# Last down projection and final norm moved to a token-major tail: PE-turned tiles, a swapped-operand last block, new final scaling and output layout

A Trainium2 kernel in raw Bass, reviewed for correctness before it was run.

## The reference

~~~python
import math
import jax, jax.numpy as jnp
from jax import lax
import numpy as np
D_MODEL = 2048
BATCH = 1
SEQ = 256
DEPTH = 2
N_A = DEPTH // 2
N_B = DEPTH - N_A
POOL_WINDOWS = (2, 4, 8, 16)
N_POOL_GROUPS = len(POOL_WINDOWS)
POOL_GROUP = D_MODEL // N_POOL_GROUPS
N_HEADS = 16
QK_NOPE_DIM = 128
QK_ROPE_DIM = 64
QK_DIM = QK_NOPE_DIM + QK_ROPE_DIM
V_DIM = 128
Q_LORA_RANK = 512
KV_LORA_RANK = 512
ROPE_BASE = 10000.0
ATTN_SCALE = 1.0 / math.sqrt(QK_DIM)
Q_BLOCK = 128
FFN_MULT = 256
D_FF = ((8 * D_MODEL + 3 * FFN_MULT - 1) // (3 * FFN_MULT)) * FFN_MULT
NORM_EPS = 1e-6
POS_OFFSET_MAX = 4096
kernel_name = "yoco_pool_mla_hybrid"
def rms_norm(x, g):
    xf = x.astype(jnp.float32)
    y = xf * lax.rsqrt(jnp.mean(xf * xf, axis=-1, keepdims=True) + NORM_EPS)
    return (y * g.astype(jnp.float32)).astype(x.dtype)
def swiglu(h, w_gate, w_up, w_down):
    return (jax.nn.silu(h @ w_gate) * (h @ w_up)) @ w_down
def rope_tables(positions):
    half = QK_ROPE_DIM // 2
    inv_freq = ROPE_BASE ** (-jnp.arange(half, dtype=jnp.float32) / half)
    ang = positions.astype(jnp.float32)[..., None] * inv_freq
    return jnp.cos(ang), jnp.sin(ang)
def apply_rope(x, cos, sin):
    half = QK_ROPE_DIM // 2
    xf = x.astype(jnp.float32)
    x1, x2 = xf[..., :half], xf[..., half:]
    out = jnp.concatenate([x1 * cos - x2 * sin, x2 * cos + x1 * sin], axis=-1)
    return out.astype(x.dtype)
def multiscale_pool_mixer(h, pool_w, pool_scale):
    S = h.shape[1]
    hf = h.astype(jnp.float32)
    cs = jnp.cumsum(hf, axis=1)
    t = jnp.arange(S)
    outs = []
    for g, w in enumerate(POOL_WINDOWS):
        sl = slice(g * POOL_GROUP, (g + 1) * POOL_GROUP)
        c = cs[..., sl]
        c_prev = jnp.pad(c, ((0, 0), (w, 0), (0, 0)))[:, :S]
        count = jnp.minimum(t + 1, w).astype(jnp.float32)[None, :, None]
        diff = (c - c_prev) / count - hf[..., sl]
        outs.append(jnp.einsum('bsc,cd->bsd', diff.astype(h.dtype), pool_w[g]))
    return jnp.concatenate(outs, axis=-1) * pool_scale
def shared_mla_kv(h, w_kv_a, kv_latent_norm, w_kv_b, cos, sin):
    B, S, _ = h.shape
    kv = h @ w_kv_a
    c_kv = rms_norm(kv[..., :KV_LORA_RANK], kv_latent_norm)
    k_pe = apply_rope(kv[..., KV_LORA_RANK:], cos, sin)
    kv_up = (c_kv @ w_kv_b).reshape(B, S, N_HEADS, QK_NOPE_DIM + V_DIM)
    return kv_up[..., :QK_NOPE_DIM], k_pe, kv_up[..., QK_NOPE_DIM:]
def causal_mla_attention(q_nope, q_pe, k_nope, k_pe, v):
    S = q_nope.shape[1]
    outs = []
    for i in range(S // Q_BLOCK):
        s0, e = i * Q_BLOCK, (i + 1) * Q_BLOCK
        sc = (jnp.einsum('bqhd,bkhd->bhqk', q_nope[:, s0:e], k_nope[:, :e])
              + jnp.einsum('bqhr,bkr->bhqk', q_pe[:, s0:e], k_pe[:, :e]))
        sc = sc.astype(jnp.float32) * ATTN_SCALE
        mask = jnp.arange(e)[None, :] <= (s0 + jnp.arange(Q_BLOCK))[:, None]
        sc = jnp.where(mask, sc, -jnp.inf)
        p = jax.nn.softmax(sc, axis=-1).astype(v.dtype)
        outs.append(jnp.einsum('bhqk,bkhd->bqhd', p, v[:, :e]))
    return jnp.concatenate(outs, axis=1)
def mla_layer_mixer(h, w_q_a, q_latent_norm, w_q_b, w_o, k_nope, k_pe, v, cos, sin):
    B, S, _ = h.shape
    q = (rms_norm(h @ w_q_a, q_latent_norm) @ w_q_b).reshape(B, S, N_HEADS, QK_DIM)
    q_nope = q[..., :QK_NOPE_DIM]
    q_pe = apply_rope(q[..., QK_NOPE_DIM:], cos[:, :, None, :], sin[:, :, None, :])
    o = causal_mla_attention(q_nope, q_pe, k_nope, k_pe, v)
    return o.reshape(B, S, N_HEADS * V_DIM) @ w_o
def setup_inputs(seed: int = 0) -> dict:
    key = jax.random.key(seed)
    ks = jax.random.split(key, 24)
    f32 = jnp.float32
    def dense(k, shape, fan_in):
        return jax.random.normal(k, shape, f32) * (fan_in ** -0.5)
    def gain(k, shape):
        return 1.0 + 0.05 * jax.random.normal(k, shape, f32)
    x = jax.random.normal(ks[0], (BATCH, SEQ, D_MODEL), f32)
    positions = (jax.random.randint(ks[1], (BATCH, 1), 0, POS_OFFSET_MAX, dtype=jnp.int32)
                 + jnp.arange(SEQ, dtype=jnp.int32)[None, :])
    return {
        "x": x,
        "positions": positions,
        "pool_norm": gain(ks[2], (N_A, D_MODEL)),
        "pool_w": dense(ks[3], (N_A, N_POOL_GROUPS, POOL_GROUP, POOL_GROUP), POOL_GROUP),
        "pool_scale": gain(ks[4], (N_A, D_MODEL)),
        "kv_in_norm": gain(ks[5], (D_MODEL,)),
        "w_kv_a": dense(ks[6], (D_MODEL, KV_LORA_RANK + QK_ROPE_DIM), D_MODEL),
        "kv_latent_norm": gain(ks[7], (KV_LORA_RANK,)),
        "w_kv_b": dense(ks[8], (KV_LORA_RANK, N_HEADS * (QK_NOPE_DIM + V_DIM)), KV_LORA_RANK),
        "attn_norm": gain(ks[9], (N_B, D_MODEL)),
        "w_q_a": dense(ks[10], (N_B, D_MODEL, Q_LORA_RANK), D_MODEL),
        "q_latent_norm": gain(ks[11], (N_B, Q_LORA_RANK)),
        "w_q_b": dense(ks[12], (N_B, Q_LORA_RANK, N_HEADS * QK_DIM), Q_LORA_RANK),
        "w_o": dense(ks[13], (N_B, N_HEADS * V_DIM, D_MODEL), N_HEADS * V_DIM),
        "ffn_norm": gain(ks[14], (DEPTH, D_MODEL)),
        "w_gate": dense(ks[15], (DEPTH, D_MODEL, D_FF), D_MODEL),
        "w_up": dense(ks[16], (DEPTH, D_MODEL, D_FF), D_MODEL),
        "w_down": dense(ks[17], (DEPTH, D_FF, D_MODEL), D_FF),
        "final_norm": gain(ks[18], (D_MODEL,)),
    }
def reference(x, positions, pool_norm, pool_w, pool_scale, kv_in_norm, w_kv_a,
              kv_latent_norm, w_kv_b, attn_norm, w_q_a, q_latent_norm, w_q_b, w_o,
              ffn_norm, w_gate, w_up, w_down, final_norm):
    cos, sin = rope_tables(positions)
    k_nope = k_pe = v = None
    for l in range(DEPTH):
        if l == N_A:
            k_nope, k_pe, v = shared_mla_kv(rms_norm(x, kv_in_norm), w_kv_a,
                                            kv_latent_norm, w_kv_b, cos, sin)
        if l < N_A:
            x = x + multiscale_pool_mixer(rms_norm(x, pool_norm[l]), pool_w[l], pool_scale[l])
        else:
            b = l - N_A
            x = x + mla_layer_mixer(rms_norm(x, attn_norm[b]), w_q_a[b], q_latent_norm[b],
                                    w_q_b[b], w_o[b], k_nope, k_pe, v, cos, sin)
        x = x + swiglu(rms_norm(x, ffn_norm[l]), w_gate[l], w_up[l], w_down[l])
    return rms_norm(x, final_norm)
_drawn_inputs = setup_inputs
def setup_inputs(seed=0):
    import zlib
    import numpy as np
    out = dict(_drawn_inputs(seed))
    spreads = {}
    factors = {'kv_in_norm': 5.579, 'kv_latent_norm': 5.946, 'attn_norm': 8.0, 'q_latent_norm': 8.0}
    for name, (base, spread) in spreads.items():
        noise = np.random.default_rng([zlib.crc32(name.encode()), seed]).standard_normal(out[name].shape)
        drawn = base * np.exp(spread * noise) if base else spread * noise
        out[name] = __import__('jax').numpy.asarray(drawn.astype(out[name].dtype))
    for name, factor in factors.items():
        out[name] = (out[name] * factor).astype(out[name].dtype)
    return out
~~~

## The kernel before

This version passed the check below.

Parts that the change does not touch are left out, as marked.

~~~python
from contextlib import ExitStack
import numpy as np
import concourse.bass as bass
from concourse import mybir
F32 = mybir.dt.float32
F32R = mybir.dt.float32r
I32 = mybir.dt.int32
ALU = mybir.AluOpType
ACT = mybir.ActivationFunctionType
P = 128
SEQ = 256
D_MODEL = 2048
D_FF = 5632
WINDOWS = (2, 4, 8, 16)
HEADS = 16
NOPE, ROPE, V_DIM = 128, 64, 128
LATENT = 512
ATTN_SCALE = 1.0 / float(np.sqrt(NOPE + ROPE))
EPS = 1e-6
DT = D_MODEL // P
LT = LATENT // P
FH = D_FF // P // 2
GROUPS = len(WINDOWS)
GT = DT // GROUPS
PAD = max(WINDOWS)
HG = HEADS // 2
WARM_UP = 10
WEIGHT_SLOTS = 8
SPLIT_SLOTS = 4
TILES = 8
DTILES = FH // 2
Y_VECTOR, Y_GPSIMD = ((0, 2), (2, 4), (4, 8), (8, 11)), ((11, 13), (13, 16))
BODY = WEIGHT_SLOTS
C_IDENT = 0
C_MASK = C_IDENT + P
C_FREQ = C_MASK + 2 * P
C_SIGN = C_FREQ + 1
C_COLS = C_SIGN + 1
SPILL = P + PAD
BAND_IN = SPILL + P
B_FIRST, B_SECOND, B_LOW, B_COLS = 0, SEQ, SEQ + P, SEQ + P + PAD
G_POOL, G_SCALE, G_KV, G_ATTN, G_FFN0, G_FFN1, G_FINAL, G_LKV, G_LQ, G_COLS = (
    0, DT, 2 * DT, 3 * DT, 4 * DT, 5 * DT, 6 * DT, 7 * DT, 7 * DT + LT, 7 * DT + 2 * LT)
def chunk_plan():
    chunks, tiles, c, t = {}, {}, 0, 0
    for name, nc_, nt in (
        ("pool", 2 * GROUPS, DT),
        ("up0", 4 * FH, 2 * FH), ("down0", 2 * DT, DT), ("up1", 4 * FH, 2 * FH), ("down1", 2 * DT, DT),
        ("qa", 2 * LT, LT), ("kva", 2 * LT, LT), ("kpe", 2, 2),
        ("heads", 4 * HG, 8 * HG), ("wo", 2 * DT, DT),
        ("up2", 4 * FH, 2 * FH), ("down2", 2 * DT, DT), ("up3", 4 * FH, 2 * FH), ("down3", 2 * DT, DT),
    ):
        chunks[name], tiles[name] = c, t
        c, t = c + nc_, t + nt
    chunks["end"] = c
    return chunks, tiles
CHUNK, TILE = chunk_plan()
SQUARED = (DT, DT, LT, LT - 2, DT, DT - 1)
def squares_before(k):
    return sum(SQUARED[:k - 1])
def chunk_elems(n):
    for ph in ("down0", "down1", "down2", "down3"):
        if CHUNK[ph] <= n < CHUNK[ph] + 2 * DT:
            return DTILES * P
    if CHUNK["heads"] <= n < CHUNK["wo"] and (n - CHUNK["heads"]) % 4 == 0:
        return TILES * P // 2
    return TILES * P
def made(n):
    return n + 1 - CHUNK["up0"]
def plus(n, i, per):
    return n if i is None else i * per + n
def trunk(nc, xT, positions, consts, bands, gains, pool_w, w_kv_a, w_k_pe, w_q_a, w_kv_k, w_kv_v, w_q_nope, w_q_pe,
          w_o, w_gate, w_up, w_down, out):
    with ExitStack() as ctx:
        def sem(name):
            return ctx.enter_context(nc.semaphore(name))
        def sb(name, shape, dt=F32):
            return ctx.enter_context(nc.sbuf_tensor(name, shape, dt))
        x = sb("x", [P, DT, SEQ])
        raw = sb("raw", [P, WEIGHT_SLOTS, DTILES * P])
        w_hi = sb("w_hi", [P, SPLIT_SLOTS, DTILES * P], F32R)
        w_lo = sb("w_lo", [P, SPLIT_SLOTS, DTILES * P], F32R)
# ... lines 83 to 96 left out
        KB = 1024
# ... lines 98 to 100 left out
        sb("scratch", [P, (9 * KB + 64) // 4])
        def at(name, shape, dt, offset):
            return nc.alloc_sbuf_tensor_at(name, shape, dt, offset=offset)
        xg = at("xg", [P, DT, 2 * SEQ], F32R, region_at)
# ... lines 105 to 119 left out
        k_buf = at("k_buf", [P, 2, 2, 2 * SEQ], F32R, region_at)
        q_buf = at("q_buf", [P, 2, 2, 2 * SEQ], F32R, region_at + 8 * KB)
        v_buf = at("v_buf", [P, 2, 2, 2, 2 * V_DIM], F32R, region_at + 16 * KB)
        qpe_buf = at("qpe_buf", [P, 2, 2 * SEQ], F32R, region_at + 24 * KB)
        kpe_buf = at("kpe_buf", [P, 2, 2 * SEQ], F32R, region_at + 28 * KB)
        heads = at("heads", [P, HEADS, 2 * SEQ], F32R, region_at + 32 * KB)
        prob = at("prob", [P, 2, 3 * P], F32, scratch_at)
        probT = at("probT", [P, 2, 2, 3 * P], F32R, scratch_at + 3 * KB)
        stat = at("stat", [P, 2, 8], F32, scratch_at + 9 * KB)
        y = at("y", [P, DT, SEQ], F32, region_at)
        pos_i = at("pos_i", [P, SEQ], I32, scratch_at + 4 * KB + KB // 2)
        angle = at("angle", [P, SEQ], F32, scratch_at)
        turns = at("turns", [P, SEQ], F32, scratch_at + KB)
        def square_of(t):
            return (cross, sums)[t % 4 // 2][:, t % 2, :]
        def mix_bank(t):
            return t % GT if t < DT - GT else GT + t % GT
        ps = ctx.enter_context(nc.psum_tensor("ps", [P, 8, 512], F32))
        SCORES, HEADS_OUT, STATS = 4, 6, 7
        x_landed = [sem(f"x_landed{q}") for q in range(4)]
        const_landed = sem("const_landed")
        gain_landed = sem("gain_landed")
        landed = [sem(f"landed{s}") for s in range(WEIGHT_SLOTS)]
        hi_ready = sem("hi_ready")
        lo_ready = sem("lo_ready")
        chunks_used = sem("chunks_used")
        evacuated = sem("evacuated")
# ... lines 147 to 188 left out
        max_ready = sem("max_ready")
        exp_ready = sem("exp_ready")
        prob_ready = sem("prob_ready")
        probT_ready = sem("probT_ready")
        probT_hi = sem("probT_hi")
        probT_split = sem("probT_split")
        head_ready = sem("head_ready")
        head_hi = sem("head_hi")
        head_split = sem("head_split")
        last_square = sem("last_square")
        y_gained = sem("y_gained")
        y_done_v = sem("y_done_v")
        y_done_p = sem("y_done_p")
        stored = sem("stored")
        v_step = sem("v_step")
        p_step = sem("p_step")
        block = ctx.enter_context(nc.Block())
        KV, Q = 0, 1
        INIT = 4
        UPS = ("up0", "up1", "up2", "up3")
        DOWNS = ("down0", "down1", "down2", "down3")
        @block.sync
        def _(sp):
            def load(n, src, i=None):
                before = n - WEIGHT_SLOTS
                if before >= CHUNK["up0"]:
                    sp.wait_ge(lo_ready, plus(made(before), i, BODY))
                elif before >= 0:
                    sp.wait_ge(chunks_used, before + 1)
                sp.dma_start(raw[:, n % WEIGHT_SLOTS, 0:chunk_elems(n)], src).then_inc(landed[n % WEIGHT_SLOTS], 16)
            def load_x(q):
                sp.dma_start(x[:, 4 * q:4 * q + 4, :], xT[:, 4 * q:4 * q + 4, :]).then_inc(x_landed[q], 16)
            load_x(0)
            sp.dma_start(gain[:, :, :], gains).then_inc(gain_landed, 16)
            load(0, pool_w[0])
            load_x(1)
# ... lines 225 to 227 left out
            load(2, pool_w[2])
            sp.dma_start(band_in[:, :, :], bands).then_inc(band_landed, 16)
            for c in range(3, 2 * GROUPS):
                load(c, pool_w[c])
            sp.dma_start(const[:, :], consts).then_inc(const_landed, 16)
            sp.dma_start(pos_i[:, :], positions.partition_broadcast(P)).then_inc(pos_landed, 16)
            def ffn(layer, half):
                up, down = UPS[2 * layer + half], DOWNS[2 * layer + half]
# ... lines 236 to 239 left out
                            of_up, part = part, of_up
                        w = w_up if of_up else w_gate
                        row = ((layer * 2 + half) * FH + c // 4) * 2 + part
                        load(CHUNK[up] + c, w[plus(row, i, 4)], i)
                peel = 1 - half
                for b in range(peel):
                    up_body(b)
                with sp.Fori(0, FH // 2 - peel) as i:
                    up_body(peel, i)
                with sp.Fori(0, DT // 4) as i:
                    for c in range(BODY):
                        load(CHUNK[down] + c, w_down[plus((layer * 2 + half) * DT * 2 + c, i, BODY)], i)
            ffn(0, 0)
            ffn(0, 1)
            for c in range(2 * LT):
                load(CHUNK["qa"] + c, w_q_a[c])
            for c in range(2 * LT):
                load(CHUNK["kva"] + c, w_kv_a[c])
            for c in range(2):
                n = CHUNK["kpe"] + c
                sp.wait_ge(lo_ready, made(n - WEIGHT_SLOTS))
                sp.dma_start(raw[:, n % WEIGHT_SLOTS, 0:TILES * ROPE], w_k_pe[c]).then_inc(
                    landed[n % WEIGHT_SLOTS], 16)
            with sp.Fori(0, HG // 2) as i:
                for g in range(2):
                    for c, w in enumerate((w_q_pe, w_q_nope, w_kv_k, w_kv_v)):
                        load(CHUNK["heads"] + 4 * g + c, w[plus(g, i, 2)], i)
            with sp.Fori(0, DT // 4) as i:
                for c in range(BODY):
                    load(CHUNK["wo"] + c, w_o[plus(2 * (c % 4) + c // 4, i, BODY)], i)
            ffn(1, 0)
            ffn(1, 1)
            for done, count, (a, b) in ((y_done_v, 1, Y_VECTOR[0]), (y_done_v, 2, Y_VECTOR[1]),
                                        (y_done_p, 1, Y_GPSIMD[0]), (y_done_v, 3, Y_VECTOR[2]),
                                        (y_done_p, 2, Y_GPSIMD[1]), (y_done_v, 4, Y_VECTOR[3])):
                sp.wait_ge(done, count)
                sp.dma_start(out[:, a:b, :], y[:, a:b, :]).then_inc(stored, 16)
            sp.wait_ge(stored, 16 * (len(Y_VECTOR) + len(Y_GPSIMD)))
        @block.tensor
        def _(pe):
            def product3(n, j, bank, moving, start, stop):
                s = n % SPLIT_SLOTS
                pe.matmul(ps[:, bank, :], w_hi[:, s, j * P:(j + 1) * P], moving, start=start, stop=False)
                return pe.matmul(ps[:, bank, 0:SEQ], w_lo[:, s, j * P:(j + 1) * P], moving[:, 0:SEQ],
                                 start=False, stop=stop)
            def bank_free(t, i=None, per=0):
                if t >= 4:
                    pe.wait_ge(evacuated, plus(t - 3, i, per))
            def long_tile(n, t, operand, kts, i=None, per=0, each=None):
                for c in range(2):
                    pe.wait_ge(lo_ready, plus(made(n + c), i, BODY))
                    if c == 0:
                        bank_free(t, i, per)
                    for j in range(kts):
# ... lines 294 to 296 left out
                        mm = product3(n + c, j, t % 4, operand[:, kt, :], kt == 0, kt == 2 * kts - 1)
                    mm.then_inc(chunks_used, 1)
            def first_tiles(n, t, xg_before, halves=(0, 1)):
                for c in range(4):
                    half, m = c // 2, c % 2
                    if half not in halves:
                        continue
                    pe.wait_ge(lo_ready, made(n + c))
                    if half == 0:
                        if t == TILE["up0"]:
                            pe.wait_ge(evacuated, t + m - 7)
                        else:
                            bank_free(t + m)
# ... lines 310 to 342 left out
            def mix(g):
                pe.wait_ge(z_ready, 2 * g + 2)
                for j in range(GT):
# ... lines 346 to 357 left out
                    pe.matmul(ps[:, bank, P:SEQ], second_lo, band[:, g, B_SECOND:B_SECOND + P], start=False,
                              stop=True).then_inc(mixed, 1)
            pool_product(0, 0)
            pool_product(0, 1)
# ... lines 362 to 372 left out
            def ffn(layer, half, xg_before, stats):
# ... lines 374 to 382 left out
                    else:
                        first_tiles(n0, t0, xg_before)
                    sum_over_partitions(stats)
                    long_tile(n0 + 4, t0 + 2, xg, TILES)
                    long_tile(n0 + 6, t0 + 3, xg, TILES)
                with pe.Fori(0, FH // 2 - peel) as i:
                    for f in range(4):
                        long_tile(n0 + BODY * peel + 2 * f, t0 + 4 * peel + f, xg, TILES, i, 4)
                n0, t0 = CHUNK[DOWNS[p]], TILE[DOWNS[p]]
                long_tile(n0, t0, act, DTILES, each=lambda kt: pe.wait_ge(act_ready, p * FH + kt + 1))
                for d in range(1, 4):
                    long_tile(n0 + 2 * d, t0 + d, act, DTILES)
                with pe.Fori(0, DT // 4 - 1) as i:
                    for d in range(4):
                        long_tile(n0 + BODY + 2 * d, t0 + 4 + d, act, DTILES, i, 4)
            ffn(0, 0, 0, 1)
            ffn(0, 1, None, None)
            for m in range(LT):
                long_tile(CHUNK["qa"] + 2 * m, TILE["qa"] + m, xg, TILES,
                          each=(lambda kt: pe.wait_ge(xg_ready, DT + kt + 1)) if m == 0 else None)
                if m == 0:
                    sum_over_partitions(2)
            for m in range(LT):
                long_tile(CHUNK["kva"] + 2 * m, TILE["kva"] + m, xk, TILES,
                          each=(lambda kt: pe.wait_ge(xg_ready, 2 * DT + kt + 1)) if m == 0 else None)
                if m == 1:
                    sum_over_partitions(3)
            def latent_stats():
                pe.wait_ge(squares_added, squares_before(5))
                pe.wait_ge(root_ready, 4)
                pe.matmul(ps[:, STATS, 0:SEQ], ones[:, :], square_sum[:, :], start=True, stop=False)
                pe.wait_ge(pair_squared, 1)
                pe.matmul(ps[:, STATS, 0:SEQ], ones[:, :], lat_square[:, 0, :], start=False,
                          stop=True).then_inc(stats_summed, 1)
            long_tile(CHUNK["kpe"], TILE["kpe"], xk, TILES, each=lambda kt: latent_stats() if kt == TILES else None)
            def key_part(g, i=None):
                n, t = CHUNK["heads"] + 4 * g + 2, TILE["heads"] + 8 * g + 4
                pe.wait_ge(lo_ready, plus(made(n), i, BODY))
                for m in range(2):
                    bank_free(t + m, i, 16)
                    for kt in range(LT):
                        mm = product3(n, m * LT + kt, (t + m) % 4, latent[:, KV, kt, :], kt == 0, kt == LT - 1)
                mm.then_inc(chunks_used, 1)
            def value_part(g, i=None):
                n, t = CHUNK["heads"] + 4 * g + 3, TILE["heads"] + 8 * g + 6
# ... lines 428 to 511 left out
            def slot(g, i=None):
# ... lines 513 to 520 left out
                if own:
                    query_part(g, i)
                    if g == 0:
                        pe.wait_ge(lat_ready, 2 * LT)
                    key_part(g, i)
                else:
# ... lines 527 to 535 left out
                if g >= 1:
                    head_output(g - 1, 0, i)
                    head_output(g - 1, 1, i)
            pe.wait_ge(lat_ready, LT)
            slot(0)
            slot(1)
# ... lines 542 to 544 left out
            slot(HG)
            wo_part(4, each=lambda kt: pe.wait_ge(head_split, kt // 2 + 1))
            for c in range(5, BODY):
                wo_part(c)
            with pe.Fori(0, DT // 4 - 1) as i:
                for c in range(BODY, 2 * BODY):
                    wo_part(c, i)
            ffn(1, 0, 3 * DT, 5)
            ffn(1, 1, None, None)
            pe.wait_ge(squares_added, squares_before(7))
            pe.wait_ge(root_ready, 6)
            pe.matmul(ps[:, STATS, 0:SEQ], ones[:, :], square_sum[:, :], start=True, stop=False)
            pe.wait_ge(last_square, 1)
            pe.matmul(ps[:, STATS, 0:SEQ], ones[:, :], gate_act[:, :], start=False, stop=True).then_inc(stats_summed, 1)
        @block.scalar
        def _(sc):
            def split(n, i=None):
                if n >= CHUNK["end"]:
                    return
                e = chunk_elems(n)
                src = raw[:, n % WEIGHT_SLOTS, 0:e]
                if CHUNK["kpe"] <= n < CHUNK["kpe"] + 2:
                    src = raw[:, n % WEIGHT_SLOTS, 0:TILES * ROPE].rearrange("p (k o c) -> p k o c", k=TILES, o=1)
                    src = src.broadcast_to([P, TILES, 2, ROPE])
                sc.wait_ge(landed[n % WEIGHT_SLOTS], plus(16 * (n // WEIGHT_SLOTS + 1), i, 16))
                if n >= CHUNK["up0"] + SPLIT_SLOTS:
                    sc.wait_ge(chunks_used, plus(n - SPLIT_SLOTS + 1, i, BODY))
                dst = w_hi[:, n % SPLIT_SLOTS, 0:e]
                if CHUNK["kpe"] <= n < CHUNK["kpe"] + 2:
                    dst = dst.rearrange("p (k o c) -> p k o c", k=TILES, o=2)
                nc.scalar.activation(dst, src, ACT.Copy).then_inc(hi_ready, 1)
            def root_of(k, features):
                sc.wait_ge(stats_summed, k)
                if k >= 2:
                    sc.wait_ge(rstd_ready, k - 1)
                nc.scalar.activation(root[:, :], ps[:, STATS, 0:SEQ], ACT.Sqrt, bias=eps[:, :],
                                     scale=1.0 / features).then_inc(root_ready, 1)
            def gained(t, tile_count, col, dst, i=None, per=0):
                sc.wait_ge(evacuated, plus(tile_count, i, per))
                nc.scalar.activation(dst[:, plus(t, i, per), 0:SEQ], x[:, plus(t, i, per), :], ACT.Identity,
                                     scale=gain[:, plus(col + t, i, per), :]).then_inc(xg_hi, 1)
            sc.wait_ge(init_ready, INIT)
            nc.scalar.activation(stat[:, 0, 7:8], eps[:, :], ACT.Sqrt)
            def pool_gain(q):
                sc.wait_ge(x_landed[q], 16)
                for t in range(GT * q, GT * q + GT):
                    nc.scalar.activation(x_pool[:, t, :], x[:, t, :], ACT.Identity,
                                         scale=gain[:, G_POOL + t, :]).then_inc(pool_gained, 1)
            def quarter_square(q):
                sc.wait_ge(x_landed[q], 16)
# ... lines 595 to 637 left out
            def ffn_tile(p, f, splits, i=None):
                n, t = CHUNK[UPS[p]] + 4 * f, TILE[UPS[p]] + 2 * f
                bank = t % 4
                sc.wait_ge(chunks_used, plus(n + 4, i, BODY))
                nc.scalar.activation(cross[:, :, :], ps[:, bank:bank + 2, SEQ:], ACT.Copy).then_inc(cross_ready, 1)
                splits[0]()
                sc.wait_ge(sums_ready, plus(p * FH + f + 1, i, 2))
                nc.scalar.activation(gate_act[:, :], sums[:, 0, :], ACT.Silu).then_inc(gate_ready, 1)
                splits[1]()
                sc.wait_ge(product_ready, plus(p * FH + f + 1, i, 2))
                nc.scalar.activation(act[:, plus(f, i, 2), 0:SEQ], product[:, :], ACT.Copy).then_inc(act_hi, 1)
                splits[2]()
            def ffn(layer, half, stats):
# ... lines 651 to 658 left out
                    ffn_tile(p, f, (lambda: split(n, i), lambda: split(n + 1, i),
                                    lambda: (split(n + 2, i), split(n + 3, i))), i)
                with sc.Fori(0, FH // 2 - 1) as i:
                    tile(0, i)
                    tile(1, i)
                tile(FH - 2)
                nothing = lambda: None
                ffn_tile(p, FH - 1, (nothing, nothing, lambda: split(n0 + 4 * FH - 1 + SPLIT_SLOTS)))
                n1, t1 = CHUNK[DOWNS[p]], TILE[DOWNS[p]]
                def down(d, i=None):
                    split(n1 + 2 * d + SPLIT_SLOTS, i)
                    if half == 1 and layer == 0:
                        gained(d, t1 + d + 1, G_ATTN, xg, i, 4)
                    if half == 1 and layer == 1:
                        if d == DT - 1:
                            nc.scalar.activation(stat[:, 0, 7:8], eps[:, :], ACT.Sqrt)
                        sc.wait_ge(evacuated, plus(t1 + d + 1, i, 4))
                        if d == DT - 1:
                            nc.scalar.activation(gate_act[:, :], x[:, d, :], ACT.Square).then_inc(last_square, 1)
                        nc.scalar.activation(y[:, plus(d, i, 4), :], x[:, plus(d, i, 4), :], ACT.Identity,
                                             scale=gain[:, plus(G_FINAL + d, i, 4), :]).then_inc(y_gained, 1)
                    split(n1 + 2 * d + 1 + SPLIT_SLOTS, i)
                with sc.Fori(0, DT // 4 - 1) as i:
                    for d in range(4):
                        down(d, i)
                for d in range(DT - 4, DT):
                    down(d)
            ffn(0, 0, 2)
            sc.wait_ge(angle_ready, 1)
            nc.scalar.activation(sin[:, :], angle[:, :], ACT.Sin).then_inc(table_ready, 1)
# ... lines 689 to 694 left out
            def lat_pair(name, m):
                n, t = CHUNK[name] + 2 * m, TILE[name] + m
                sc.wait_ge(chunks_used, n + 4)
                sc.wait_ge(evacuated, t)
                nc.scalar.activation(cross[:, :, :], ps[:, t % 4:t % 4 + 2, SEQ:], ACT.Copy).then_inc(cross_ready, 1)
            def lat_split(which, number, col):
                for t in range(LT):
                    if t % 2 == 0:
                        sc.wait_ge(lat_scaled, 2 * number + t // 2 + 1)
                    nc.scalar.activation(latent[:, which, t, 0:SEQ], lat_raw[:, t, :], ACT.Identity,
                                         scale=gain[:, col + t, :]).then_inc(lat_hi, 1)
            n0 = CHUNK["qa"]
            for w in range(3):
# ... lines 708 to 839 left out
                    d = 4 * (c // BODY) + c % 4
                    gained(d, t1 + d + 1, G_FFN1, xg, i, 4)
            for c in range(4, BODY):
                wo(c)
            with sc.Fori(0, DT // 4 - 1) as i:
                for c in range(BODY, 2 * BODY):
                    wo(c, i)
            ffn(1, 0, 6)
            ffn(1, 1, None)
            root_of(7, D_MODEL)
        @block.vector
        def _(ve):
            steps = [0, None, 0]
            def step(ins):
                steps[0] += 1
                ins.then_inc(v_step, 1)
                ve.wait_ge(v_step, plus(steps[0], steps[1], steps[2]))
            def loop(count, per, body):
                with ve.Fori(0, count) as i:
                    start = steps[0]
# ... lines 860 to 864 left out
            def split(n, i=None):
# ... lines 866 to 869 left out
                if CHUNK["kpe"] <= n < CHUNK["kpe"] + 2:
# ... lines 871 to 873 left out
                    lo = lo.rearrange("p (k o c) -> p k o c", k=TILES, o=2)
                ve.wait_ge(hi_ready, plus(made(n), i, BODY))
                nc.vector.tensor_tensor(lo, src, hi.bitcast(F32), ALU.subtract).then_inc(lo_ready, 1)
            def rstd_of(k):
                ve.wait_ge(root_ready, k)
                nc.vector.reciprocal(rstd[:, :], root[:, :]).then_inc(rstd_ready, 1)
                ve.wait_ge(rstd_ready, k)
            def gained(t, col, dst, number, i=None, per=0):
                ve.wait_ge(xg_hi, plus(number, i, per))
                nc.vector.scalar_tensor_tensor(
# ... lines 884 to 941 left out
            def ffn_tile(p, f, splits, i=None):
# ... lines 943 to 950 left out
                splits[0]()
                ve.wait_ge(gate_ready, plus(p * FH + f + 1, i, 2))
                nc.vector.tensor_tensor(product[:, :], gate_act[:, :], sums[:, 1, :], ALU.mult).then_inc(product_ready, 1)
                splits[1]()
                ve.wait_ge(act_hi, plus(p * FH + f + 1, i, 2))
                nc.vector.tensor_tensor(act[:, plus(f, i, 2), SEQ:], product[:, :],
                                        act[:, plus(f, i, 2), 0:SEQ].bitcast(F32),
                                        ALU.subtract).then_inc(act_ready, 1)
                splits[2]()
            def into_x(t, d, used, i=None, per=0):
                b = t % 4
                xd = x[:, plus(d, i, per), :]
                ve.wait_ge(chunks_used, plus(used, i, BODY))
                step(nc.vector.tensor_tensor(xd, ps[:, b, 0:SEQ], xd, ALU.add))
                nc.vector.tensor_tensor(xd, ps[:, b, SEQ:], xd, ALU.add).then_inc(evacuated, 1)
            def ffn(layer, half, stats, xg_before):
                p = 2 * layer + half
# ... lines 968 to 975 left out
                                    lambda: (split(n + 2, i), split(n + 3, i))), i)
                with ve.Fori(0, FH // 2 - 1) as i:
                    tile(0, i)
                    tile(1, i)
                tile(FH - 2)
                nothing = lambda: None
                ffn_tile(p, FH - 1, (nothing, nothing, lambda: split(n0 + 4 * FH - 1 + SPLIT_SLOTS)))
                crossed[0] += FH
                n1, t1 = CHUNK[DOWNS[p]], TILE[DOWNS[p]]
                def down(d, i=None):
                    split(n1 + 2 * d + SPLIT_SLOTS, i)
                    into_x(t1 + d, d, n1 + 2 * d + 2, i, 4)
                    if half == 1 and layer == 0:
                        gained(d, G_ATTN, xg, xg_before + d + 1, i, 4)
                    split(n1 + 2 * d + 1 + SPLIT_SLOTS, i)
                loop(DT // 4 - 1, 4, lambda i: [down(d, i) for d in range(4)])
                for d in range(DT - 4, DT):
                    down(d)
            ffn(0, 0, 2, None)
# ... lines 995 to 1003 left out
            def lat_add(name, m):
# ... lines 1005 to 1007 left out
                if m > 0:
                    ve.wait_ge(lat_sum, 1 if name == "qa" else 3)
                nc.vector.tensor_tensor(sums[:, :, :], ps[:, t % 4:t % 4 + 2, 0:SEQ], cross[:, :, :],
                                        ALU.add).then_inc(evacuated, 2)
                ve.wait_ge(evacuated, t + 2)
            def lat_scale(m):
                r = rstd[:, :].rearrange("p (o t) -> p o t", o=1).broadcast_to([P, 2, SEQ])
                nc.vector.tensor_tensor(lat_raw[:, m:m + 2, :], sums[:, :, :], r, ALU.mult).then_inc(lat_sum, 1)
            def lat_rstd_of(number):
                ve.wait_ge(root_ready, 4 + number)
                nc.vector.reciprocal(lat_rstd[:, :], root[:, :]).then_inc(rstd_ready, 1)
                ve.wait_ge(rstd_ready, 4 + number)
            def lat_norm(which, number, col, beside=(lambda: None, lambda: None)):
# ... lines 1021 to 1183 left out
                    into_x(t1 + d, d, n1 + c + 1, i, 4)
                split(n1 + c + SPLIT_SLOTS, i)
                if c // 4 % 2:
                    gained(d, G_FFN1, xg, 3 * DT + d + 1, i, 4)
            for c in range(4, BODY):
                wo(c)
            loop(DT // 4 - 1, 4, lambda i: [wo(c, i) for c in range(BODY, 2 * BODY)])
            ffn(1, 0, 6, None)
            ffn(1, 1, None, None)
            rstd_of(7)
            for a, b in Y_VECTOR:
                ve.wait_ge(y_gained, b)
                r = rstd[:, :].rearrange("p (o t) -> p o t", o=1).broadcast_to([P, b - a, SEQ])
                nc.vector.tensor_tensor(y[:, a:b, :], y[:, a:b, :], r, ALU.mult).then_inc(y_done_v, 1)
        @block.gpsimd
        def _(gp):
            steps = [0, None, 0]
            def step(ins):
                steps[0] += 1
                ins.then_inc(p_step, 1)
                gp.wait_ge(p_step, plus(steps[0], steps[1], steps[2]))
            for ap, value in ((ones[:, :], 1.0), (eps[:, :], EPS), (band[:, :, :].bitcast(F32), 0.0),
                              (stat[:, :, :], 0.0)):
                nc.gpsimd.memset(ap, value).then_inc(init_ready, 1)
            gp.wait_ge(init_ready, INIT)
            gp.wait_ge(band_landed, 16)
            nc.gpsimd.tensor_copy(band[:, :, B_FIRST:B_FIRST + SPILL], band_in[:, :, 0:SPILL]).then_inc(band_ready, 1)
            nc.gpsimd.tensor_copy(band[:, :, B_SECOND:B_SECOND + P], band_in[:, :, SPILL:]).then_inc(band_ready, 1)
            gp.wait_ge(band_ready, 2)
            nc.gpsimd.tensor_tensor(band[:, :, B_LOW:B_LOW + PAD], band_in[:, :, 0:PAD],
                                    band[:, :, B_FIRST:B_FIRST + PAD].bitcast(F32), ALU.subtract).then_inc(band_ready, 1)
            def add_square(k, src, d, i=None):
                step(nc.gpsimd.tensor_tensor(square[:, :], src, src, ALU.mult))
                nc.gpsimd.tensor_tensor(square_sum[:, :], square_sum[:, :], square[:, :],
                                        ALU.add).then_inc(squares_added, 1)
                gp.wait_ge(squares_added, plus(squares_before(k) + d + 1, i, 4))
            def start_sum(k):
                gp.wait_ge(stats_summed, k)
                step(nc.gpsimd.memset(square_sum[:, :], 0.0))
            def stream_squares(k, phase):
                start_sum(k)
                def tile(d, i=None):
                    gp.wait_ge(evacuated, plus(TILE[phase] + d + 1, i, 4))
                    add_square(k, x[:, plus(d, i, 4), :], d, i)
                start = steps[0]
# ... lines 1229 to 1252 left out
            latent_squares(3, 0)
            gp.wait_ge(chunks_used, CHUNK["kva"])
            step(nc.gpsimd.memset(kpe_buf[:, :, :].bitcast(F32), 0.0))
            latent_squares(4, 1)
            n = CHUNK["qa"] + 16 + SPLIT_SLOTS
            gp.wait_ge(lo_ready, made(n - 1))
            split(n)
            def rotate(dst, k, i=None):
                gp.wait_ge(rope_swapped, plus(4 * k, i, 8))
                nc.gpsimd.tensor_tensor(dst[:, :], dst[:, :], cos[:, :], ALU.mult)
                step(nc.gpsimd.tensor_tensor(product[:, :], product[:, :], sin[:, :], ALU.mult))
                nc.gpsimd.tensor_tensor(dst[:, :], dst[:, :], product[:, :], ALU.add).then_inc(rope_done, 1)
            def pair_lo(g, part, dst, ready, i):
                gp.wait_ge(pair_hi_ready, plus(2 * g + part, i, 4))
                nc.gpsimd.tensor_tensor(dst[:, g % 2, :, SEQ:], sums[:, :, :], dst[:, g % 2, :, 0:SEQ].bitcast(F32),
                                        ALU.subtract).then_inc(ready, 1)
# ... lines 1269 to 1276 left out
            slot(0)
            slot(1)
            start = steps[0]
            with gp.Fori(0, HG // 2 - 1) as i:
                steps[1:] = [i, 2]
                slot(2, i)
                slot(3, i)
            steps[:] = [start + HG - 2, None, 0]
            stream_squares(5, "wo")
            stream_squares(6, "down3")
            gp.wait_ge(rstd_ready, 7)
            for a, b in Y_GPSIMD:
                gp.wait_ge(y_gained, b)
                r = rstd[:, :].rearrange("p (o t) -> p o t", o=1).broadcast_to([P, b - a, SEQ])
                nc.gpsimd.tensor_tensor(y[:, a:b, :], y[:, a:b, :], r, ALU.mult).then_inc(y_done_p, 1)
def shape_constants():
    c = np.zeros((P, C_COLS), np.float32)
    c[:, C_IDENT:C_IDENT + P] = np.eye(P)
    row, col = np.arange(P)[:, None], np.arange(P)[None, :]
    c[:, C_MASK + P:C_MASK + 2 * P] = np.where(col <= row, 0.0, -1.0e30)
    half = ROPE // 2
    freq = np.float32(10000.0) ** (-np.arange(half, dtype=np.float32) / np.float32(half))
    c[:, C_FREQ] = np.tile(freq, P // half)
    c[:, C_SIGN] = np.tile(np.repeat([-1.0, 1.0], half), P // ROPE)
# ... lines 1301 to 1313 left out
def kernel(**inputs):
# ... lines 1315 to 1334 left out
        "w_q_a": by_tiles(a["w_q_a"][0], TILES, 1),
        "w_kv_k": by_tiles(kvb[:, :, :NOPE].reshape(LATENT, -1), LT, 2),
        "w_kv_v": values.transpose(2, 1, 0, 3).reshape(HG, P, LT * 2 * V_DIM),
        "w_q_nope": by_tiles(qb[:, :, :NOPE].reshape(LATENT, -1), LT, 2),
        "w_q_pe": by_tiles(qb[:, :, NOPE:].reshape(LATENT, -1), LT, 1),
        "w_o": by_tiles(a["w_o"][0], TILES, 1),
        "w_gate": np.concatenate([by_tiles(w, TILES, 1) for w in a["w_gate"]]),
        "w_up": np.concatenate([by_tiles(w, TILES, 1) for w in a["w_up"]]),
        "w_down": np.concatenate([by_tiles(w, DTILES, 1) for w in np.split(down, 4)]),
    }
    arrays = {k: np.ascontiguousarray(v) for k, v in arrays.items()}
    nc = bacc.Bacc("TRN2", target_bir_lowering=False, num_devices=1)
    args = [nc.dram_tensor(k, v.shape, mybir.dt.from_np(v.dtype), kind="ExternalInput").ap()
            for k, v in arrays.items()]
    out = nc.dram_tensor("out", (P, DT, SEQ), F32, kind="ExternalOutput").ap()
    trunk(nc, *args, out)
    got = run_bass_kernel_spmd(nc, [arrays], core_ids=[0]).results[0]["out"]
    return got.transpose(1, 0, 2).reshape(D_MODEL, SEQ).T.reshape(1, SEQ, D_MODEL)
~~~

## The change

The change shortens the kernel's tail by finishing in token-major layout. The first twelve output tiles of the last down projection are computed as before and turned by TensorE in groups of four. The last 512 columns are computed directly with tokens on the partitions, accumulating onto a transposed residual in PSUM. The final norm then becomes a per-partition sum of squares (ScalarE accumulator), a per-token reciprocal root and a row gain. VectorE and ScalarE share the scaling, and the rows are stored per token half.

~~~diff
--- before.py
+++ after.py
@@ -28,9 +28,14 @@
 WEIGHT_SLOTS = 8
 SPLIT_SLOTS = 4
 TILES = 8
 DTILES = FH // 2
-Y_VECTOR, Y_GPSIMD = ((0, 2), (2, 4), (4, 8), (8, 11)), ((11, 13), (13, 16))
+COLS = 4 * P
+LAST = D_MODEL // COLS
+LAST_DT = DT - COLS // P
+KPC = 2
+LAST_CHUNKS = FH // KPC
+Y_CUTS = (0, D_MODEL * 5 // 16, D_MODEL * 5 // 8, D_MODEL * 13 // 16, D_MODEL)
 BODY = WEIGHT_SLOTS
 C_IDENT = 0
 C_MASK = C_IDENT + P
 C_FREQ = C_MASK + 2 * P
@@ -47,21 +52,21 @@
         ("pool", 2 * GROUPS, DT),
         ("up0", 4 * FH, 2 * FH), ("down0", 2 * DT, DT), ("up1", 4 * FH, 2 * FH), ("down1", 2 * DT, DT),
         ("qa", 2 * LT, LT), ("kva", 2 * LT, LT), ("kpe", 2, 2),
         ("heads", 4 * HG, 8 * HG), ("wo", 2 * DT, DT),
-        ("up2", 4 * FH, 2 * FH), ("down2", 2 * DT, DT), ("up3", 4 * FH, 2 * FH), ("down3", 2 * DT, DT),
+        ("up2", 4 * FH, 2 * FH), ("down2", 2 * DT, DT), ("up3", 4 * FH, 2 * FH), ("down3", 2 * LAST_DT, LAST_DT), ("last", LAST_CHUNKS, 2),
     ):
         chunks[name], tiles[name] = c, t
         c, t = c + nc_, t + nt
     chunks["end"] = c
     return chunks, tiles
 CHUNK, TILE = chunk_plan()
-SQUARED = (DT, DT, LT, LT - 2, DT, DT - 1)
+SQUARED = (DT, DT, LT, LT - 2, DT)
 def squares_before(k):
     return sum(SQUARED[:k - 1])
 def chunk_elems(n):
     for ph in ("down0", "down1", "down2", "down3"):
-        if CHUNK[ph] <= n < CHUNK[ph] + 2 * DT:
+        if CHUNK[ph] <= n < CHUNK[ph] + 2 * (LAST_DT if ph == "down3" else DT):
             return DTILES * P
     if CHUNK["heads"] <= n < CHUNK["wo"] and (n - CHUNK["heads"]) % 4 == 0:
         return TILES * P // 2
     return TILES * P
@@ -69,9 +74,9 @@
     return n + 1 - CHUNK["up0"]
 def plus(n, i, per):
     return n if i is None else i * per + n
 def trunk(nc, xT, positions, consts, bands, gains, pool_w, w_kv_a, w_k_pe, w_q_a, w_kv_k, w_kv_v, w_q_nope, w_q_pe,
-          w_o, w_gate, w_up, w_down, out):
+          w_o, w_gate, w_up, w_down, w_last, final_gain, out):
     with ExitStack() as ctx:
         def sem(name):
             return ctx.enter_context(nc.semaphore(name))
         def sb(name, shape, dt=F32):
@@ -125,16 +130,20 @@
         heads = at("heads", [P, HEADS, 2 * SEQ], F32R, region_at + 32 * KB)
         prob = at("prob", [P, 2, 3 * P], F32, scratch_at)
         probT = at("probT", [P, 2, 2, 3 * P], F32R, scratch_at + 3 * KB)
         stat = at("stat", [P, 2, 8], F32, scratch_at + 9 * KB)
-        y = at("y", [P, DT, SEQ], F32, region_at)
+        y = at("y", [P, 2, D_MODEL], F32, region_at)
+        gain_row = at("gain_row", [P, D_MODEL], F32, region_at + 16 * KB)
+        last_stat = at("last_stat", [P, 2, LAST + 4], F32, region_at + 24 * KB)
         pos_i = at("pos_i", [P, SEQ], I32, scratch_at + 4 * KB + KB // 2)
         angle = at("angle", [P, SEQ], F32, scratch_at)
         turns = at("turns", [P, SEQ], F32, scratch_at + KB)
         def square_of(t):
             return (cross, sums)[t % 4 // 2][:, t % 2, :]
         def mix_bank(t):
             return t % GT if t < DT - GT else GT + t % GT
+        def last_bank(q, s):
+            return 4 + 2 * (q % 2) + s
         ps = ctx.enter_context(nc.psum_tensor("ps", [P, 8, 512], F32))
         SCORES, HEADS_OUT, STATS = 4, 6, 7
         x_landed = [sem(f"x_landed{q}") for q in range(4)]
         const_landed = sem("const_landed")
@@ -194,12 +203,18 @@
         probT_split = sem("probT_split")
         head_ready = sem("head_ready")
         head_hi = sem("head_hi")
         head_split = sem("head_split")
-        last_square = sem("last_square")
+        turned = sem("turned")
+        last_done = sem("last_done")
+        row_landed = sem("row_landed")
+        last_squared = sem("last_squared")
+        last_sum = sem("last_sum")
+        last_root = sem("last_root")
+        last_rstd = sem("last_rstd")
         y_gained = sem("y_gained")
         y_done_v = sem("y_done_v")
-        y_done_p = sem("y_done_p")
+        y_done_a = sem("y_done_a")
         stored = sem("stored")
         v_step = sem("v_step")
         p_step = sem("p_step")
         block = ctx.enter_context(nc.Block())
@@ -245,9 +260,10 @@
                 for b in range(peel):
                     up_body(b)
                 with sp.Fori(0, FH // 2 - peel) as i:
                     up_body(peel, i)
-                with sp.Fori(0, DT // 4) as i:
+                tiles = LAST_DT if (layer, half) == (1, 1) else DT
+                with sp.Fori(0, tiles // 4) as i:
                     for c in range(BODY):
                         load(CHUNK[down] + c, w_down[plus((layer * 2 + half) * DT * 2 + c, i, BODY)], i)
             ffn(0, 0)
             ffn(0, 1)
@@ -268,14 +284,16 @@
                 for c in range(BODY):
                     load(CHUNK["wo"] + c, w_o[plus(2 * (c % 4) + c // 4, i, BODY)], i)
             ffn(1, 0)
             ffn(1, 1)
-            for done, count, (a, b) in ((y_done_v, 1, Y_VECTOR[0]), (y_done_v, 2, Y_VECTOR[1]),
-                                        (y_done_p, 1, Y_GPSIMD[0]), (y_done_v, 3, Y_VECTOR[2]),
-                                        (y_done_p, 2, Y_GPSIMD[1]), (y_done_v, 4, Y_VECTOR[3])):
-                sp.wait_ge(done, count)
-                sp.dma_start(out[:, a:b, :], y[:, a:b, :]).then_inc(stored, 16)
-            sp.wait_ge(stored, 16 * (len(Y_VECTOR) + len(Y_GPSIMD)))
+            for c in range(LAST_CHUNKS):
+                load(CHUNK["last"] + c, w_last[c])
+            for half in range(2):
+                for done, k in ((y_done_v, 0), (y_done_a, 2), (y_done_v, 1), (y_done_a, 3)):
+                    sp.wait_ge(done, 2 * half + k % 2 + 1)
+                    cols = slice(Y_CUTS[k], Y_CUTS[k + 1])
+                    sp.dma_start(out[half, :, cols], y[:, half, cols]).then_inc(stored, 16)
+            sp.wait_ge(stored, 2 * 4 * 16)
         @block.tensor
         def _(pe):
             def product3(n, j, bank, moving, start, stop):
                 s = n % SPLIT_SLOTS
@@ -388,8 +406,10 @@
                 with pe.Fori(0, FH // 2 - peel) as i:
                     for f in range(4):
                         long_tile(n0 + BODY * peel + 2 * f, t0 + 4 * peel + f, xg, TILES, i, 4)
                 n0, t0 = CHUNK[DOWNS[p]], TILE[DOWNS[p]]
+                if p == 3:
+                    return
                 long_tile(n0, t0, act, DTILES, each=lambda kt: pe.wait_ge(act_ready, p * FH + kt + 1))
                 for d in range(1, 4):
                     long_tile(n0 + 2 * d, t0 + d, act, DTILES)
                 with pe.Fori(0, DT // 4 - 1) as i:
@@ -550,13 +570,54 @@
                 for c in range(BODY, 2 * BODY):
                     wo_part(c, i)
             ffn(1, 0, 3 * DT, 5)
             ffn(1, 1, None, None)
-            pe.wait_ge(squares_added, squares_before(7))
-            pe.wait_ge(root_ready, 6)
-            pe.matmul(ps[:, STATS, 0:SEQ], ones[:, :], square_sum[:, :], start=True, stop=False)
-            pe.wait_ge(last_square, 1)
-            pe.matmul(ps[:, STATS, 0:SEQ], ones[:, :], gate_act[:, :], start=False, stop=True).then_inc(stats_summed, 1)
+            def turn(q, bank):
+                for s in range(2):
+                    for j in range(COLS // P):
+                        mm = pe.transpose(ps[:, bank + s, j * P:(j + 1) * P],
+                                          x[:, q * COLS // P + j, s * P:(s + 1) * P], const[:, C_IDENT:C_IDENT + P])
+                    mm.then_inc(turned, 1)
+            def residual(s):
+                for j in range(COLS // P):
+                    pe.matmul(ps[:, last_bank(LAST - 1, s), j * P:(j + 1) * P], x[:, LAST_DT + j, s * P:(s + 1) * P],
+                              const[:, C_IDENT:C_IDENT + P], start=(j == 0), stop=False, is_transpose=True)
+            def last_part(c, s):
+                n = CHUNK["last"] + c
+                w = n % SPLIT_SLOTS
+                dst = ps[:, last_bank(LAST - 1, s), :]
+                for j in range(KPC):
+                    kt = KPC * c + j
+                    hi, lo = (act[:, kt, part * SEQ + s * P:part * SEQ + (s + 1) * P] for part in range(2))
+                    wh, wl = w_hi[:, w, j * COLS:(j + 1) * COLS], w_lo[:, w, j * COLS:(j + 1) * COLS]
+                    pe.matmul(dst, hi, wh, start=False, stop=False)
+                    pe.matmul(dst, hi, wl, start=False, stop=False)
+                    mm = pe.matmul(dst, lo, wh, start=False, stop=(kt == FH - 1))
+                return mm
+            n0, t0 = CHUNK["down3"], TILE["down3"]
+            for d in range(LAST_DT):
+                long_tile(n0 + 2 * d, t0 + d, act, DTILES,
+                          each=(lambda kt: pe.wait_ge(act_ready, 3 * FH + kt + 1)) if d == 0 else None)
+                if d in (4, 8):
+                    pe.wait_ge(evacuated, t0 + d)
+                    turn(d // 4 - 1, last_bank(d // 4 - 1, 0))
+            pe.wait_ge(y_gained, 4)
+            for s in range(2):
+                residual(s)
+            both = LAST_CHUNKS - SPLIT_SLOTS
+            for c in range(both):
+                pe.wait_ge(lo_ready, made(CHUNK["last"] + c))
+                last_part(c, 0)
+                last_part(c, 1).then_inc(chunks_used, 1)
+                if c == 0:
+                    pe.wait_ge(evacuated, t0 + LAST_DT)
+                    turn(LAST - 2, last_bank(LAST - 2, 0))
+            for c in range(both, LAST_CHUNKS):
+                pe.wait_ge(lo_ready, made(CHUNK["last"] + c))
+                mm = last_part(c, 0)
+            mm.then_inc(last_done, 1)
+            for c in range(both, LAST_CHUNKS):
+                last_part(c, 1).then_inc(chunks_used, 1)
         @block.scalar
         def _(sc):
             def split(n, i=None):
                 if n >= CHUNK["end"]:
@@ -664,20 +725,14 @@
                 tile(FH - 2)
                 nothing = lambda: None
                 ffn_tile(p, FH - 1, (nothing, nothing, lambda: split(n0 + 4 * FH - 1 + SPLIT_SLOTS)))
                 n1, t1 = CHUNK[DOWNS[p]], TILE[DOWNS[p]]
+                if p == 3:
+                    return
                 def down(d, i=None):
                     split(n1 + 2 * d + SPLIT_SLOTS, i)
                     if half == 1 and layer == 0:
                         gained(d, t1 + d + 1, G_ATTN, xg, i, 4)
-                    if half == 1 and layer == 1:
-                        if d == DT - 1:
-                            nc.scalar.activation(stat[:, 0, 7:8], eps[:, :], ACT.Sqrt)
-                        sc.wait_ge(evacuated, plus(t1 + d + 1, i, 4))
-                        if d == DT - 1:
-                            nc.scalar.activation(gate_act[:, :], x[:, d, :], ACT.Square).then_inc(last_square, 1)
-                        nc.scalar.activation(y[:, plus(d, i, 4), :], x[:, plus(d, i, 4), :], ACT.Identity,
-                                             scale=gain[:, plus(G_FINAL + d, i, 4), :]).then_inc(y_gained, 1)
                     split(n1 + 2 * d + 1 + SPLIT_SLOTS, i)
                 with sc.Fori(0, DT // 4 - 1) as i:
                     for d in range(4):
                         down(d, i)
@@ -845,9 +900,41 @@
                 for c in range(BODY, 2 * BODY):
                     wo(c, i)
             ffn(1, 0, 6)
             ffn(1, 1, None)
-            root_of(7, D_MODEL)
+            nc.scalar.dma_start(gain_row[:, :], final_gain.partition_broadcast(P)).then_inc(row_landed, 16)
+            nc.scalar.activation(last_stat[:, 0, LAST + 3:], eps[:, :], ACT.Sqrt)
+            def last_square(q, s):
+                nc.scalar.activation(y[:, s, q * COLS:(q + 1) * COLS], ps[:, last_bank(q, s), :], ACT.Square,
+                                     accum_out=last_stat[:, s, q:q + 1]).then_inc(last_squared, 1)
+            def turned_squares(q):
+                for s in range(2):
+                    sc.wait_ge(turned, 2 * q + s + 1)
+                    last_square(q, s)
+            n1 = CHUNK["down3"]
+            for c in range(2 * LAST_DT + LAST_CHUNKS):
+                split(n1 + c + SPLIT_SLOTS)
+                if c in (9, 17):
+                    turned_squares(c // 8 - 1)
+                if c == 2 * LAST_DT + 1:
+                    turned_squares(LAST - 2)
+            for s in range(2):
+                if s == 0:
+                    sc.wait_ge(last_done, 1)
+                else:
+                    sc.wait_ge(chunks_used, CHUNK["end"])
+                last_square(LAST - 1, s)
+                sc.wait_ge(last_squared, 2 * LAST - 1 + s)
+                sc.wait_ge(last_sum, s + 1)
+                nc.scalar.activation(last_stat[:, s, LAST:LAST + 1], last_stat[:, s, LAST - 1:LAST], ACT.Sqrt,
+                                     bias=last_stat[:, s, LAST + 2:LAST + 3],
+                                     scale=1.0 / D_MODEL).then_inc(last_root, 1)
+                sc.wait_ge(last_rstd, s + 1)
+                sc.wait_ge(y_gained, 2 * LAST - 1 + s)
+                for k in (2, 3):
+                    cols = slice(Y_CUTS[k], Y_CUTS[k + 1])
+                    nc.scalar.activation(y[:, s, cols], y[:, s, cols], ACT.Copy,
+                                         scale=last_stat[:, s, LAST + 1:LAST + 2]).then_inc(y_done_a, 1)
         @block.vector
         def _(ve):
             steps = [0, None, 0]
             def step(ins):
@@ -981,8 +1068,10 @@
                 nothing = lambda: None
                 ffn_tile(p, FH - 1, (nothing, nothing, lambda: split(n0 + 4 * FH - 1 + SPLIT_SLOTS)))
                 crossed[0] += FH
                 n1, t1 = CHUNK[DOWNS[p]], TILE[DOWNS[p]]
+                if p == 3:
+                    return
                 def down(d, i=None):
                     split(n1 + 2 * d + SPLIT_SLOTS, i)
                     into_x(t1 + d, d, n1 + 2 * d + 2, i, 4)
                     if half == 1 and layer == 0:
@@ -1189,13 +1278,41 @@
                 wo(c)
             loop(DT // 4 - 1, 4, lambda i: [wo(c, i) for c in range(BODY, 2 * BODY)])
             ffn(1, 0, 6, None)
             ffn(1, 1, None, None)
-            rstd_of(7)
-            for a, b in Y_VECTOR:
-                ve.wait_ge(y_gained, b)
-                r = rstd[:, :].rearrange("p (o t) -> p o t", o=1).broadcast_to([P, b - a, SEQ])
-                nc.vector.tensor_tensor(y[:, a:b, :], y[:, a:b, :], r, ALU.mult).then_inc(y_done_v, 1)
+            def last_gain(q, s):
+                ve.wait_ge(last_squared, 2 * q + s + 1)
+                cols = slice(q * COLS, (q + 1) * COLS)
+                nc.vector.tensor_tensor(y[:, s, cols], ps[:, last_bank(q, s), :], gain_row[:, cols],
+                                        ALU.mult).then_inc(y_gained, 1)
+            n1, t1 = CHUNK["down3"], TILE["down3"]
+            ve.wait_ge(row_landed, 16)
+            for c in range(2 * LAST_DT + LAST_CHUNKS):
+                if c % 2 == 1 and c < 2 * LAST_DT:
+                    into_x(t1 + c // 2, c // 2, n1 + c + 1)
+                split(n1 + c + SPLIT_SLOTS)
+                if c in (9, 17):
+                    last_gain(c // 8 - 1, 0)
+                    last_gain(c // 8 - 1, 1)
+                if c == 2 * LAST_DT + 1:
+                    last_gain(LAST - 2, 0)
+                    last_gain(LAST - 2, 1)
+            for s in range(2):
+                step(nc.vector.tensor_tensor(last_stat[:, s, 0:1], last_stat[:, s, 0:1], last_stat[:, s, 1:2], ALU.add))
+                step(nc.vector.tensor_tensor(last_stat[:, s, 0:1], last_stat[:, s, 0:1], last_stat[:, s, 2:3], ALU.add))
+                nc.vector.tensor_scalar(last_stat[:, s, LAST + 2:LAST + 3], last_stat[:, s, 0:1], 1.0 / D_MODEL, EPS,
+                                        ALU.mult, ALU.add).then_inc(last_sum, 1)
+            for s in range(2):
+                last_gain(LAST - 1, s)
+                ve.wait_ge(last_root, s + 1)
+                nc.vector.reciprocal(last_stat[:, s, LAST + 1:LAST + 2],
+                                     last_stat[:, s, LAST:LAST + 1]).then_inc(last_rstd, 1)
+                ve.wait_ge(last_rstd, s + 1)
+                ve.wait_ge(y_gained, 2 * LAST - 1 + s)
+                for k in (0, 1):
+                    cols = slice(Y_CUTS[k], Y_CUTS[k + 1])
+                    nc.vector.tensor_scalar(y[:, s, cols], y[:, s, cols], last_stat[:, s, LAST + 1:LAST + 2], None,
+                                            ALU.mult).then_inc(y_done_v, 1)
         @block.gpsimd
         def _(gp):
             steps = [0, None, 0]
             def step(ins):
@@ -1282,14 +1399,8 @@
                 slot(2, i)
                 slot(3, i)
             steps[:] = [start + HG - 2, None, 0]
             stream_squares(5, "wo")
-            stream_squares(6, "down3")
-            gp.wait_ge(rstd_ready, 7)
-            for a, b in Y_GPSIMD:
-                gp.wait_ge(y_gained, b)
-                r = rstd[:, :].rearrange("p (o t) -> p o t", o=1).broadcast_to([P, b - a, SEQ])
-                nc.gpsimd.tensor_tensor(y[:, a:b, :], y[:, a:b, :], r, ALU.mult).then_inc(y_done_p, 1)
 def shape_constants():
     c = np.zeros((P, C_COLS), np.float32)
     c[:, C_IDENT:C_IDENT + P] = np.eye(P)
     row, col = np.arange(P)[:, None], np.arange(P)[None, :]
@@ -1340,13 +1451,16 @@
         "w_o": by_tiles(a["w_o"][0], TILES, 1),
         "w_gate": np.concatenate([by_tiles(w, TILES, 1) for w in a["w_gate"]]),
         "w_up": np.concatenate([by_tiles(w, TILES, 1) for w in a["w_up"]]),
         "w_down": np.concatenate([by_tiles(w, DTILES, 1) for w in np.split(down, 4)]),
+        "w_last": down[3 * FH * P:, LAST_DT * P:].reshape(LAST_CHUNKS, KPC, P, COLS).transpose(0, 2, 1, 3).reshape(
+            LAST_CHUNKS, P, KPC * COLS),
+        "final_gain": a["final_norm"].reshape(D_MODEL),
     }
     arrays = {k: np.ascontiguousarray(v) for k, v in arrays.items()}
     nc = bacc.Bacc("TRN2", target_bir_lowering=False, num_devices=1)
     args = [nc.dram_tensor(k, v.shape, mybir.dt.from_np(v.dtype), kind="ExternalInput").ap()
             for k, v in arrays.items()]
-    out = nc.dram_tensor("out", (P, DT, SEQ), F32, kind="ExternalOutput").ap()
+    out = nc.dram_tensor("out", (2, P, D_MODEL), F32, kind="ExternalOutput").ap()
     trunk(nc, *args, out)
     got = run_bass_kernel_spmd(nc, [arrays], core_ids=[0]).results[0]["out"]
-    return got.transpose(1, 0, 2).reshape(D_MODEL, SEQ).T.reshape(1, SEQ, D_MODEL)
+    return got.reshape(1, SEQ, D_MODEL)
~~~

## The check

The check is the build for the chip, then a run in the instruction-level simulator with its race detector on. The run must end, and the outputs must be finite and agree with the reference within bounds. The ways it can end:

A. it passes
B. a data race: two accesses to the same memory (SBUF, PSUM or DRAM) that nothing orders, a PSUM bank conflict among them
C. a semaphore race: a wait that different increments can meet, or an increment or clear that is not ordered with a wait and can change what the wait sees
D. deadlock or hang: instructions wait on each other for ever, whether the build finds the cycle, the simulator stops, or the run times out
E. NaN or inf turns up in an output or on the way
F. wrong values: finite, but they differ from the reference by more than the check allows
G. a read of memory that was never written or still holds another tile's data, or an access out of bounds
H. the build refuses the kernel: no space, an operand or instruction that the hardware rules do not allow, or a check of the builder such as low-precision accumulation
I. the chip stops the program with an error

## The review, before the run

**Chunk counts.** `down3` starts at chunk 538 with 24 chunks, `last` at 562 with 11, and the end is 573. The up3 tail already splits through 541. The new loops call `split(n1 + c + SPLIT_SLOTS)` for c = 0..34, which is 542..576; on ScalarE everything from 573 returns at once. VectorE's matching guard is in unshown lines. SP issues 3 × 8 loads and then 11. `chunk_elems` gives 1408 through 561 and 1024 after, which matches `KPC * COLS`.

**Split slots at the end.** TensorE holds chunks 569..572 for both token halves, exactly four slots. ScalarE's split of 572 needs `chunks_used` ≥ 569, which the c = 6 increment supplies. The second-half increments bring the total to 573, the value ScalarE waits for. No cycle.

**Turn handshakes.**
- At d = 4 TensorE waits for `evacuated` ≥ t0 + 4. VectorE supplies it at c = 7, needing splits through n1 + 10, whose gate is `chunks_used` ≥ n1 + 7, and `chunks_used` ≥ n1 + 8 for `into_x`. TensorE has already reached n1 + 10.
- ScalarE's squares at c = 9 follow a split gated on n1 + 10, already met. The d = 8 / c = 17 pair works the same way.
- `turn(2)` needs `into_x` of tile 11 at c = 23. ScalarE's c = 25 split needs n1 + 26, reached by the chunk after that turn. No deadlock.

**PSUM banks.** The long tiles stay in banks 0–3. Turns 0 and 2 use banks 4–5; turn 1 and the last block use 6–7.
- `pe.wait_ge(y_gained, 4)` precedes `residual`. Each `last_gain` follows its `last_squared`, so both readers of 6–7 are done. It also covers 4–5 before turn 2.
- The old STATS read of bank 7 is ordered through `rstd_of(6)`, `act_ready` and `evacuated`.
- At the end ScalarE reads bank 6 while TensorE writes bank 7.

**Written bits: the least trusted place.** `residual` uses fp32 `is_transpose=True` with `start=(j == 0)`, then every projection matmul has `start=False`. The first transpose clears the whole bank's bits. The other three overwrite their own columns and set bits, and the matmuls then add over all 512. The Trainium skill's "PSUM — Partial Sum Buffer" says fp32 transposes set the bits, unlike 2-byte ones, so the residual survives. The remaining risk is a builder or simulator objection to a non-starting transpose.

**SBUF overlays.** `y` (16 KB), `gain_row` (8 KB) and `last_stat` lie inside the 32 KB of `xg`. ScalarE's last `ffn_tile` waits for `chunks_used` ≥ 538, so all `xg` reads have finished before the row DMA or any square is written. `act` must be disjoint from `xg`, since both are live in the up phase. `const` survives the first FFN layer to attention, so the second layer's same buffers leave the identity intact.

**Tail semaphores.** `last_squared` reaches 8, ScalarE only. `y_gained` reaches 8, VectorE only. Waits of `2 * LAST - 1 + s` give 7 and 8. VectorE's sums follow `last_squared` ≥ 6, with `step` between dependent adds. `last_sum`, `last_root` and `last_rstd` go up once per half in order. Each `y_done` reaches 4, and eight stores give 128.

**y columns.** ScalarE's square is scratch, overwritten by VectorE after `last_squared`. Final scaling splits at column 1280, so the engines do not overlap.

**Removed stats.** `SQUARED` loses only its last entry. Stats round 7 is gone on all four engines that used it.

**Layout and numerics.** `w_last` places row (2c + j)·128 + p at column block j, matching `kt = KPC * c + j`. The three products hi·hi, hi·lo and lo·hi match `product3`. The root is √(ss₃/D + (ss₀₋₂/D + ε)). `last_stat` columns are written before they are read. `out[half, p]` is token 128·half + p, so the reshape is right. Dict order matches the new arguments.

**Operands.** Each VectorE gain has one PSUM input. `ACT.Copy` with a per-partition scale is a small build risk.

Chances: A 77%, B 5%, C 2%, D 3%, E 1%, F 4%, G 2%, H 5%, I 1%.
Forecast: A.

## The result

The version passed the check. It also gave the right result on a Trainium2 chip.

## Why

The version passed, and the chip gave the right result. The arguments below are read from the code. The slips beside them are not run.

**Residual in PSUM.** `residual` writes four column blocks of one bank with `start=(j == 0)` and `is_transpose=True`. Every projection product that follows has `start=False`. By the Trainium skill's page "PSUM — Partial Sum Buffer", a start clears the written-bits of the whole bank on the quadrants it writes. An fp32 transpose was measured to set the bits of its own outputs. The first block therefore clears, all four set, and the products add to the residual across 512 columns. With a start on every block, the last would clear the bits of the first three. By that page, the next product would then overwrite the residual in 384 columns on the chip.

**Banks 6 and 7 used twice.** Turn 1 fills them, ScalarE squares from them, then VectorE multiplies them by the gain. `pe.wait_ge(y_gained, 4)` stands before `residual`. `last_gain` waits on `last_squared` before it reads, so four gains mean that both readers are done. A wait on `last_squared` at 4 would not by itself have covered VectorE's reads. The same wait covers banks 4 and 5 before `turn(LAST - 2, ...)`.

**Split slots at the end.** `both = LAST_CHUNKS - SPLIT_SLOTS` is 7, so chunks 569 to 572 are held until the second half has used them. That is four chunks in four slots. ScalarE's split of 572 waits for `chunks_used` at 569, which chunk 568 gives in the first loop. With `both` at 6, TensorE would wait in the first-half loop for chunk 572. The increment for 568 would stand in the later second-half loop, and ScalarE's split would wait for it: a deadlock.

**Interleaved turns.** At d = 4 TensorE waits for `evacuated` at t0 + 4. VectorE gives it at c = 7, where `into_x` needs `chunks_used` at n1 + 8. TensorE has by then issued the products that bring it to n1 + 10. ScalarE takes the squares at c = 9, after a split gated on n1 + 10. The turn at d = 8 has the same offsets. At c = 25 the split gate is n1 + 26, which the last block's chunk c = 1 reaches right after `turn(LAST - 2, ...)`.

**Two engines on y and last_stat.** ScalarE's square output in `y` is scratch. VectorE overwrites it only after `ve.wait_ge(last_squared, 2 * q + s + 1)`. The sums of the first three squares follow `last_squared` at 6, because the gains for q = 2 have run. The dependent adds go through `step`, which waits on its own increment. Both engines wait for `y_gained` at 7 or 8 before scaling, and the cuts meet at column 1280.

**Memory taken over from xg.** The row DMA is issued after ScalarE's last `ffn_tile`, which waits for `chunks_used` at 538. All products reading `xg` in the up phase have finished by then. Issued before that phase, the DMA would have overwritten operands in use.

**Numerics.** The bias column holds ss₀₋₂/D + EPS and the scale is 1/D on the fourth sum, so the root is that of the full mean square plus EPS. The three products in `last_part` are those of `product3`.

**Not settled.** The place of `act` and `const`, VectorE's guard in `split` and the rest of the `loop` helper are in lines left out. The passing run covers them without showing how. No error figure and no time is given, so neither the accuracy margin nor any speed gain is known.

## On a chip

A simulator pass leaves open whether fp32 transposes set the written-bits on silicon as the model has it; the Trainium skill's PSUM page says they were measured to do so on trn2. The chip run reported here gave the right result, which agrees with that for this kernel, but it is one reported result and does not show that a timing-dependent fault is impossible.

## The review in hindsight

The forecast was right. The deciding step was on the written-bits: "The first transpose clears the whole bank's bits. The other three overwrite their own columns and set bits, and the matmuls then add over all 512." It named this as the least trusted place and closed it with a measured rule, leaving only a possible objection of the builder or the simulator, which did not come.

The slot count was equally useful: chunks 569 to 572 fill "exactly four slots", and the increment that frees the split of 572 comes from c = 6, before the loop that withholds increments. That rules out a hang over the split slots.

There is one small gap. The review never says what orders `residual`'s reads of x tiles 12 to 15 against the last write of those tiles. They are written by `into_x` in the previous down projection, and the tail's wait for `evacuated` at t0 + 8 lies beyond all of those counts. The doubt over `ACT.Copy` with a per-partition scale was reasonable to list; the build accepted it.

## What to carry to other kernels

When a value is put into a PSUM bank in several column blocks and then accumulated upon, let only the first block issued carry the start, check that it covers every quadrant the later blocks write, and check that the seeding instruction sets the written-bits at all; 1- or 2-byte transposes were measured not to. When a loop holds back its release increments, count the buffers it holds against the slots, and find the increment that frees the last one earlier in code order. When a bank has two readers, make the next writer wait on both, or on one that is itself ordered after the other.
